# A change to a kernel

A Trainium2 kernel in raw Bass. Each change is traced through the code before it is run; then its result is given, and at the end why.

## The inputs

From the reference program:

~~~python
D_MODEL = 1024
BATCH = 1
SEQ = 512
DEPTH = 2
CHUNK = 64
N_MIXERS = 2
POOL_WINDOWS = (2, 4, 8, 16)
N_POOL_GROUPS = len(POOL_WINDOWS)
POOL_GROUP_DIM = D_MODEL // N_POOL_GROUPS
SGU_BLOCK = 128
SGU_GROUPS = 4
SGU_DIM = D_MODEL
SGU_GROUP_DIM = SGU_DIM // SGU_GROUPS
N_MEM = 256
MEM_HEADS = 4
MEM_HEAD_DIM = D_MODEL // MEM_HEADS
D_FF = 4 * D_MODEL
EPS = 1e-6
N_A_LAYERS = (DEPTH + 1) // 2
N_B_LAYERS = DEPTH // 2
kernel_name = "hybrid_pool_sgu_memory_trunk"
_drawn_inputs = setup_inputs
def setup_inputs(seed: int = 0) -> dict:
    key = jax.random.key(seed)
    ks = jax.random.split(key, 24)
    f32 = jnp.float32
    def nrm(k, shape, scale):
        return jax.random.normal(k, shape, f32) * scale
    def gain(k, shape):
        return 1.0 + 0.05 * jax.random.normal(k, shape, f32)
    out_scale = 0.5
    return {
        "x": jax.random.normal(ks[0], (BATCH, SEQ, D_MODEL), f32),
        "mem": jax.random.normal(ks[1], (BATCH, N_MEM, D_MODEL), f32),
        "norm_mix_g": gain(ks[2], (DEPTH, D_MODEL)),
        "norm_mem_g": gain(ks[3], (DEPTH, D_MODEL)),
        "norm_memkv_g": gain(ks[4], (DEPTH, D_MODEL)),
        "norm_ffn_g": gain(ks[5], (DEPTH, D_MODEL)),
        "final_norm_g": gain(ks[6], (D_MODEL,)),
        "pool_w": nrm(ks[7], (N_A_LAYERS, N_POOL_GROUPS, POOL_GROUP_DIM, POOL_GROUP_DIM), POOL_GROUP_DIM ** -0.5),
        "pool_scale": 0.5 + 0.05 * jax.random.normal(ks[8], (N_A_LAYERS, D_MODEL), f32),
        "sgu_w_in": nrm(ks[9], (N_B_LAYERS, D_MODEL, 2 * SGU_DIM), D_MODEL ** -0.5),
        "sgu_ln_g": gain(ks[10], (N_B_LAYERS, SGU_DIM)),
        "sgu_ln_b": nrm(ks[11], (N_B_LAYERS, SGU_DIM), 0.02),
        "sgu_w_s": nrm(ks[12], (N_B_LAYERS, SGU_GROUPS, SGU_BLOCK, SGU_BLOCK), 0.5 * SGU_BLOCK ** -0.5),
        "sgu_b_s": gain(ks[13], (N_B_LAYERS, SGU_GROUPS, SGU_BLOCK)),
        "sgu_w_out": nrm(ks[14], (N_B_LAYERS, SGU_DIM, D_MODEL), out_scale * SGU_DIM ** -0.5),
        "mem_w_q": nrm(ks[15], (DEPTH, D_MODEL, D_MODEL), D_MODEL ** -0.5),
        "mem_w_kv": nrm(ks[16], (DEPTH, D_MODEL, 2 * D_MODEL), D_MODEL ** -0.5),
        "mem_w_o": nrm(ks[17], (DEPTH, D_MODEL, D_MODEL), out_scale * D_MODEL ** -0.5),
        "ffn_w1": nrm(ks[18], (DEPTH, D_MODEL, D_FF), D_MODEL ** -0.5),
        "ffn_w2": nrm(ks[19], (DEPTH, D_FF, D_MODEL), out_scale * D_FF ** -0.5),
    }
def setup_inputs(seed=0):
    import zlib
    import numpy as np
    out = dict(_drawn_inputs(seed))
    spreads = {}
    factors = {'norm_mem_g': 8.0, 'norm_memkv_g': 8.0, 'sgu_ln_g': 8.0, 'sgu_ln_b': 8.0, 'sgu_b_s': 4.402}
    for name, (base, spread) in spreads.items():
        noise = np.random.default_rng([zlib.crc32(name.encode()), seed]).standard_normal(out[name].shape)
        drawn = base * np.exp(spread * noise) if base else spread * noise
        out[name] = __import__('jax').numpy.asarray(drawn.astype(out[name].dtype))
    for name, factor in factors.items():
        out[name] = (out[name] * factor).astype(out[name].dtype)
    return out
~~~

## The kernel

This version passes the check below. Parts that the changes do not touch are left out, as marked.

~~~python
import numpy as np
import concourse.bass as bass
from concourse import mybir
F32 = mybir.dt.float32
F32R = mybir.dt.float32r
ALU = mybir.AluOpType
ACT = mybir.ActivationFunctionType
AX_X = mybir.AxisListType.X
P = 128
D = 1024
S = 512
NMEM = 256
# ... lines 13 to 16 left out
ST = S // P
NT = NMEM // P
FB = FF // D
# ... lines 20 to 24 left out
RING = 4
AHEAD = RING - 1
BANKS = 8
WARM = 18
MEM_PIECES = ((0, 2), (2, 4), (4, 8))
# ... lines 30 to 49 stand in the diff
MLP = len(MLP_STEPS)
PARTS = (("k0", 8), ("v0", 4), ("pool", 2), ("v0b", 4), ("q0", 8), ("o0", 8), ("f0", MLP),
         ("sv", 8), ("su", 8), ("k1", 8), ("v1", 8), ("so", 8), ("q1", 8), ("o1", 8), ("f1", MLP))
CHUNKS = sum(n for _, n in PARTS)
QUARTERS = ("11", "12", "21", "22")
STAGE = {"P1": ("sum", 0), "P5": ("sum", 1), "P6": ("sum", 2), "P4": ("sum", 3), "P3": ("22", 0), "P7": ("22", 1),
         "P2": ("21", 0)}
SUM_BUFFER = {"sum": 0, "22": 2, "21": 4}
ADDS = {"P1": ("sum", "12"), "P5": ("sum", "22"), "P3": ("22", "12"), "P6": ("sum", "21")}
REFILLS = {"P2": "21", "P7": "22", "P4": "11"}
PAIR_X, PAIR_A, PAIR_Y, PAIR_E = 0, 2, 4, 6
ROWS_PAIR = {"P1": PAIR_X, "P6": PAIR_X, "P7": PAIR_X, "P4": PAIR_X, "P2": PAIR_Y, "P5": PAIR_Y, "P3": PAIR_Y}
# ... lines 62 to 73 stand in the diff
    return LAST_SLOTS[p] if b == FB - 1 else (len(ORDER) * b + ORDER.index(p)) % 3
def slot_before(b, p):
    order = [(a, q) for a in range(FB) for q in ORDER]
    for a, q in reversed(order[:order.index((b, p))]):
# ... lines 78 to 81 left out
    at, base = 0, {}
# ... lines 83 to 87 left out
    at, raw, table = 0, 0, []
# ... lines 89 to 97 left out
class Numbers:
    def __init__(self):
        self.bank = {}
# ... lines 101 to 115 left out
    def add(self, key, *kinds, at=None):
        maps = {"bank": self.bank, "ready": self.ready, "hi": self.hi, "lo": self.lo, "z": self.z}
        for kind in kinds:
            if kind == "bank":
                p = self.next if at is None else at
                if at is None:
                    self.next = (p + 1) % BANKS
                self.phys[key], self.prev[key] = p, self.user.get(p, -1) + 1
                self.user[p] = self.count["bank"]
            maps[kind][key] = self.count[kind]
            self.count[kind] += 1
# ... lines 127 to 142 left out
    def row_chunk(self, name, i, nt, *kinds, at=None):
        if i % 4 < 3:
            self.used[self.chunk[name] + i] = self.count["ready"]
            self.count["ready"] += 1
        else:
            for t in range(nt):
                r = i // 4 * nt + t
                self.add((name, r), "bank", "ready", *kinds, at=at and at[r])
            self.used[self.chunk[name] + i] = self.count["ready"] - 1
    def walk(self):
# ... lines 153 to 167 left out
        for part in range(2):
            self.kv_chunk("v0", 4 + part, None)
            for m in range(4 * part, 4 * part + 4):
                self.add(("pool", m), "bank", "ready", at=m % 4)
        self.tiles("xg_mem0", KT, "hi", "lo")
        for i in range(6, KT):
# ... lines 174 to 183 stand in the diff
        self.next = 2
        self.tiles("ws", 1, "hi", "lo")
# ... lines 186 to 191 left out
        self.tiles("sp", 8, "bank", "ready", "z", "hi", "lo")
# ... lines 193 to 220 left out
                self.tiles(f"s{l}{h - 1}", 2, "bank", "ready")
# ... lines 222 to 232 left out
    def mlp_order(self, l):
# ... lines 234 to 237 left out
        for j, step in enumerate(MLP_STEPS):
# ... lines 239 to 244 left out
            if (l,) + step == (0, "D", FB - 1, "P4", 1):
                for m in range(4, 8):
                    self.add(("xt", m), "ready")
            if (l,) + step == (1, "D", FB - 1, "P4", 0):
                self.add(("last", 0), "ready")
                continue
            self.add((f,) + step, "ready")
            self.used[base + j] = self.count["ready"] - 1
        for p in ("P1", "P7", "P2", "P5", "P3", "P6", "P4"):
# ... lines 254 to 268 stand in the diff
    C = chunk_bases()
    N = Numbers()
    FIRST_SLOT = nc.sbuf_base + (-nc.sbuf_base) % 64
    place = [FIRST_SLOT]
    def at(offset, name, shape, dt=F32):
# ... lines 274 to 278 left out
    KB = 1024
# ... lines 280 to 289 left out
    y_rows = at(b_off + tile_bytes, "y_rows", [P, ST, D])
# ... lines 291 to 293 left out
    w_hi = at(region(RING * 4 * KB), "w_hi", [P, RING, 1024], F32R)
    w_lo = at(region(RING * 4 * KB), "w_lo", [P, RING, 1024], F32R)
# ... lines 296 to 301 left out
    up_22 = at(kv_off, "up_22", [P, 2, 1024])
# ... lines 303 to 331 left out
    xs = {"P1": quarter_tiles(a_off, "xs_a11"), "P2": quarter_tiles(a_off + 8 * KB, "xs_a12"),
          "P5": quarter_tiles(a_off + 16 * KB, "xs_s1"), "P6": quarter_tiles(a_off + 24 * KB, "xs_s2"),
          "P3": quarter_tiles(q_off, "xs_s4"), "P7": quarter_tiles(q_off + 8 * KB, "xs_s3"),
          "P4": quarter_tiles(p_off, "xs_a22")}
    slots = [quarter_tiles(b_off, "slot_0"), quarter_tiles(b_off + 8 * KB, "slot_1"), quarter_tiles(p_off + 8 * KB, "slot_2")]
    a11 = at(band_off, "a11", [P, 4, NMEM])
    a12 = at(x_off, "a12", [P, 4, NMEM])
    a22 = at(x_off + 4 * KB, "a22", [P, 4, NMEM])
# ... lines 340 to 342 left out
    kept_p5 = at(sq_off, "kept_p5", [P, 4, NMEM])
    xs_s3 = at(z_off, "xs_s3", [P, 4, NMEM])
    last_s2 = at(z_off, "last_s2", [P, 4, NMEM])
    staged = [at(a_off + 16 * KB + 4 * KB * i, f"staged_{i}", [P, 2, 512]) for i in range(3)]
# ... lines 347 to 376 left out
    r2 = at(region(64), "r2", [P, ST])
    negative_r2 = at(region(64), "negative_r2", [P, ST])
    assert place[0] <= nc.sbuf_usable_end, (place[0], nc.sbuf_usable_end)
    psum = nc.alloc_psum_tensor("psum", [P, BANKS, S], F32)
    def sem(name):
        return nc.alloc_semaphore(name)
    w_loaded = [sem(f"w_loaded{i}") for i in range(RING)]
# ... lines 384 to 391 left out
    whi_ready = sem("whi_ready")
    wlo_ready = sem("wlo_ready")
# ... lines 394 to 426 left out
    lastsq_ready = sem("lastsq_ready")
    scaled_ready = sem("scaled_ready")
    lastbias_ready = sem("lastbias_ready")
    quarter_loaded = [sem(f"quarter_loaded{i}") for i in range(6)]
    quarter_added = [sem(f"quarter_added{i}") for i in range(4)]
    up_loaded = [sem(f"up_loaded{i}") for i in range(6)]
    up_added = [sem(f"up_added{i}") for i in range(4)]
    gained_ready = sem("gained_ready")
    xs_step = sem("xs_step")
    rows_taken = sem("rows_taken")
# ... lines 437 to 442 left out
    h_ready = sem("h_ready")
# ... lines 444 to 450 stand in the diff
    lastr_ready = sem("lastr_ready")
    def gain(name, m):
        i = GAINS.index(name) * 8 + m
# ... lines 454 to 466 left out
    def step(l, kind, b, p, h):
        return C[f"f{l}"] + STEP_AT[kind, b, p, h]
    def mlp_step(c):
        for l in range(2):
            if C[f"f{l}"] <= c < C[f"f{l}"] + MLP:
                return (l,) + MLP_STEPS[c - C[f"f{l}"]]
# ... lines 473 to 479 stand in the diff
    KEPT = ("P1", "P5", "P3", "P4")
    SUMS = ("P2", "P6", "P7")
    def kept_count(l, b, p):
        return 4 * (FB * l + b) + KEPT.index(p) + 1
    def sum_count(l, b, p):
        return 3 * (FB * l + b) + SUMS.index(p) + 1
# ... lines 486 to 488 left out
        return 4 * (FB * l + b) + i
# ... lines 490 to 497 stand in the diff
        return y_rows[:, 2 * i:2 * i + 2, COLS[j]]
    assert first_raw(0) % RING == first_raw(1) % RING
    with nc.Block() as block:
        @block.sync
        def _(sp):
            def load(c, slot):
                sp.dma_start(w_raw[:, slot, :], weights[c]).then_inc(w_loaded[slot], 16)
# ... lines 505 to 511 stand in the diff
                    quarter(l, kind, b + 1, REFILLS[p], half)
            def mem_piece(i):
                k = slice(*MEM_PIECES[i])
                sp.dma_start(mem0_raw[:, k, :], mem_t[:, k, :]).then_inc(mem_loaded[i], 16)
            def x_half(half):
                k = slice(KT // 2 * half, KT // 2 * (half + 1))
                sp.dma_start(x[:, k, :], x_t[:, k, :]).then_inc(x_loaded[half], 16)
            def rows_half(half):
                t = slice(ST // 2 * half, ST // 2 * (half + 1))
                sp.dma_start(x_tok[:, t, :], x_rows[:, t, :]).then_inc(rows_loaded[half], 16)
            def next_load(r):
                sp.wait_ge(wlo_ready, N.split[r - RING] + 1)
# ... lines 524 to 542 left out
            def mlp_loads(l):
                sp.wait_ge(psum_ready, N.ready[f"pv{l}{HEADS - 1}", 1] + 1)
# ... lines 545 to 548 left out
                for i, name in enumerate(("11", "21")):
                    for half in range(2):
                        sp.wait_ge(wlo_ready, N.split[first_raw(l) + 2 * i + half - RING] + 1)
                        quarter(l, "U", 0, name, half)
                sp.wait_ge(lo_ready, N.lo[f"xs{l}", "P4"] + 1)
                for half in range(2):
                    quarter(l, "D", 0, "11", half)
                refill(l, "U", 0, "P4")
                refill(l, "U", 0, "P2")
# ... lines 558 to 568 stand in the diff
            r = first_raw(0)
            for i, p in enumerate(("P4", "P2")):
                for half in range(2):
                    sp.wait_ge(wlo_ready, step(0, "U", FB - 1, p, half) + 1)
                    load(r + 2 * i + half, (r + 2 * i + half) % RING)
            for r in range(first_raw(0) + RING, first_raw(1)):
                next_load(r)
            mlp_loads(1)
            for t in range(2):
                sp.wait_ge(out_ready[(3, 0)[t]], 1)
                sp.dma_start(out[1 - t], out_rows[:, 1 - t, :]).then_inc(out_stored, 16)
            for t in range(2, ST):
                sp.wait_ge(out_ready[1], t - 1)
                sp.dma_start(out[t, :, COLS[0]], out_rows[:, t, COLS[0]]).then_inc(out_stored, 16)
            sp.wait_ge(out_stored, 16 * (2 + 2 * 2))
        @block.scalar
        def _(act):
            def hi_weights(c):
# ... lines 587 to 589 left out
                if c >= RING:
                    act.wait_ge(psum_ready, N.used[c - RING] + 1)
                act.wait_ge(w_loaded[r % RING], 16 * (r // RING + 1))
                act.activation(w_hi[:, slot, :], w_raw[:, r % RING, :], ACT.Copy, scale=row_gain(c)).then_inc(whi_ready, 1)
            def hi_quarter(c):
                l, kind, b, p, half = mlp_step(c)
                part, added = STAGE[p]
                i = SUM_BUFFER[part] + half
                loaded, adds = (up_loaded, up_added) if kind == "U" else (quarter_loaded, quarter_added)
                act.wait_ge(psum_ready, N.used[c - RING] + 1)
                if added == 0:
                    act.wait_ge(loaded[i], 16 * (FB * l + b + 1))
# ... lines 602 to 608 stand in the diff
                else:
                    hi_weights(c)
            def hi_ahead(l, kind, b, p, half):
                hi_any(step(l, kind, b, p, half) + AHEAD)
            def hi(dst, src, scale=1.0):
                act.activation(dst, src, ACT.Copy, scale=scale).then_inc(hi_ready, 1)
# ... lines 615 to 657 left out
            act.activation(band_hi[:, :, 0, 0:PAD], band_raw[:, :, BAND:], ACT.Copy).then_inc(edge_hi_ready, 1)
# ... lines 659 to 695 left out
            def attention(l, stat):
# ... lines 697 to 725 left out
                for m in range(8):
# ... lines 727 to 730 left out
                    act.activation(xg[:, m, :], x[:, m, :], ACT.Copy, scale=gain(f"ffn{l}", m)).then_inc(gained_ready, 1)
# ... lines 732 to 736 left out
            def mlp(l):
                def ahead(kind, b, p, half):
                    hi_ahead(l, kind, b, p, half)
                def keep(b, p, tile, at, half=None):
                    act.wait_ge(psum_ready, N.ready[f"f{l}", "U", b, p, 1 if half is None else half] + 1)
                    if half is None:
                        act.activation(wide(tile), pair(at), ACT.Copy).then_inc(kept_ready, 1)
                    else:
                        act.activation(wide(tile)[:, half], psum[:, at + half, :], ACT.Copy).then_inc(
                            kept_ready if half else kept_half, 1)
# ... lines 747 to 753 left out
                def squared(b, i, tile, ready=None):
                    if ready is not None:
                        act.wait_ge(sum_ready, sum_count(l, b, ready))
                        act.activation(tile[:], tile[:], ACT.Relu, scale=1.0 if ready == "P2" else -1.0).then_inc(relu_ready, 1)
                    act.wait_ge(relu_ready, 3 * (FB * l + b) + i + 1)
                    act.activation(tile[:], tile[:], ACT.Square).then_inc(h_ready, 1)
                def last_quarter(b):
# ... lines 761 to 764 left out
                    act.activation(wide(a21), pair(PAIR_A), ACT.Relu).then_inc(kept_ready, 1)
                    act.wait_ge(kept_ready, kept_count(l, b, "P4"))
                    act.activation(a21[:], a21[:], ACT.Square).then_inc(h_ready, 1)
                def operand(b, p, src, h=None, summed=None):
                    if h is not None:
                        act.wait_ge(h_ready, h_count(l, b, h))
                    if summed is not None:
                        act.wait_ge(s_step, s_count(l, b, summed))
                    before = slot_before(b, p)
                    if before is not None:
                        a, q = before
                        act.wait_ge(psum_ready, N.ready[f"f{l}", "D", a, q, 1] + 1)
                    hi(slots[slot_of(b, p)][0][:], src[:])
                def stage(i):
                    b, p = STAGED[i]
                    scale = negative_r2 if p == "P5" else r2
                    for t in range(2):
                        if p == "P5" and t == 0:
                            act.wait_ge(tile_ready, 2 * l + 1)
                        else:
                            act.wait_ge(psum_ready, N.ready[f"f{l}", "D", b, p, 1] + 1)
                        row = 2 * ROWS_PART[p][0] + t
                        act.activation(staged[i][:, t, :], psum[:, rows_pair(b, p) + t, :], ACT.Copy,
                                       scale=scale[:, row:row + 1]).then_inc(staged_ready, 1)
                def rows_tile(n):
                    act.wait_ge(psum_ready, N.ready["xy", l, n] + 1)
                    act.activation(y_rows[:, n // 2, COLS[n % 2]], psum[:, (4, 5, 6, 7)[n % 4], :], ACT.Copy).then_inc(rows_taken, 1)
# ... lines 792 to 799 left out
                keep_p1(0)
# ... lines 801 to 809 stand in the diff
                operand(0, "P1", a11, h=0)
# ... lines 811 to 825 left out
                for b in range(FB - 1):
# ... lines 827 to 868 left out
                    squared(c, 2, a22, "P7")
# ... lines 870 to 874 left out
                ahead("D", b, "P6", 0)
# ... lines 876 to 903 stand in the diff
                ahead("D", b, "P3", 0)
                ahead("D", b, "P3", 1)
                operand(b, "P7", a21, summed=4)
                ahead("D", b, "P6", 0)
                ahead("D", b, "P6", 1)
                operand(b, "P4", a22, h=2)
# ... lines 910 to 913 left out
            def last_rows():
# ... lines 915 to 948 left out
                for t in range(2, ST):
                    scaled_out(t, COLS[1], out_ready[2])
                    act.wait_ge(out_ready[2], t - 1)
                    act.dma_start(out[t, :, COLS[1]], out_rows[:, t, COLS[1]]).then_inc(out_stored, 16)
# ... lines 953 to 955 left out
                hi_residual_tile(("xt", m), "mix1", m)
# ... lines 957 to 968 left out
            for i in range(8):
# ... lines 970 to 976 left out
                if i % 4 == 3:
                    for t in range(ST):
                        r = i // 4 * 4 + t
                        act.wait_ge(psum_ready, N.ready["sv", r] + 1)
# ... lines 981 to 1023 left out
        def _(dve):
            def lo_weights(c):
# ... lines 1026 to 1028 left out
                dve.wait_ge(whi_ready, c + 1)
                g = row_gain(c)
                if isinstance(g, float):
                    dve.tensor_tensor(w_lo[:, slot, :], w_raw[:, raw, :], w_hi[:, slot, :].bitcast(F32),
                                      ALU.subtract).then_inc(wlo_ready, 1)
                else:
                    dve.scalar_tensor_tensor(out=w_lo[:, slot, :], in0=w_raw[:, raw, :], scalar=g,
                                             in1=w_hi[:, slot, :].bitcast(F32), op0=ALU.mult,
                                             op1=ALU.subtract).then_inc(wlo_ready, 1)
            def lo_any(c):
                if mlp_step(c) is None:
                    lo_weights(c)
# ... lines 1041 to 1047 stand in the diff
            def lo(n, dst, src, hi_part):
                dve.wait_ge(hi_ready, n + 1)
# ... lines 1050 to 1057 left out
            def reciprocal_root(out_ap, sd_ap, value, nt, ready):
                def step(ins):
                    root_steps[0] += 1
                    ins.then_inc(root_step, 1)
                    dve.wait_ge(root_step, root_steps[0])
# ... lines 1063 to 1172 left out
            for part in range(2):
# ... lines 1174 to 1180 left out
                dve.wait_ge(taken, N.bank["pool", 4 * part + 3] + 1)
# ... lines 1182 to 1245 left out
            def gained(i, j, after):
                dve.wait_ge(rows_read, read_count(1, FB - 1, after))
                dve.tensor_tensor(out_rows[:, 2 * i:2 * i + 2, COLS[j]], y_part(i, j),
                                  last_gain[:, None, COLS[j]].broadcast_to([P, 2, 512]), ALU.mult).then_inc(scaled_ready, 1)
            def mlp(l, stat, norm):
                def ahead(kind, b, p, half):
                    lo_ahead(l, kind, b, p, half)
# ... lines 1253 to 1261 left out
                def up_sum(b, p, tile, before, added, kept_tile, kept_p, half=None):
# ... lines 1263 to 1267 left out
                    if half is None:
                        dve.tensor_tensor(wide(tile), pair(added), wide(kept_tile), ALU.add).then_inc(sum_ready, 1)
# ... lines 1270 to 1276 left out
                def c22(b, half=None):
                    up_sum(b, "P7", a22, "P4", PAIR_A, kept_p5, "P5", half)
                def operand(b, p, src):
                    hi_part, lo_part = slots[slot_of(b, p)]
                    lo(N.hi[f"f{l}", b, p], lo_part[:], src[:], hi_part[:]).then_inc(lo_ready, 1)
                def sum_s1(b):
# ... lines 1283 to 1286 left out
                    dve.tensor_tensor(s1[:], a22[:], a21[:], ALU.subtract).then_inc(s_step, 1)
# ... lines 1288 to 1297 left out
                def sum_s3(b):
                    dve.wait_ge(s_step, s_count(l, b, 1))
                    dve.tensor_tensor(a21[:], a11[:], a21[:], ALU.subtract).then_inc(s_step, 1)
                def sum_s2(b):
                    part_done(b, "P1")
                    dve.wait_ge(s_step, s_count(l, b, 2))
                    dve.scalar_tensor_tensor(out=a11[:], in0=s1[:], scalar=-1.0, in1=a11[:], op0=ALU.mult,
                                             op1=ALU.subtract).then_inc(s_step, 1)
                def sum_s4(b):
                    part_done(b, "P2")
                    dve.wait_ge(s_step, s_count(l, b, 3))
                    dve.scalar_tensor_tensor(out=a12[:], in0=a12[:], scalar=-1.0, in1=a11[:], op0=ALU.mult,
                                             op1=ALU.subtract).then_inc(s_step, 1)
                def read(b, p, tile_waits=False):
# ... lines 1312 to 1322 stand in the diff
                        dve.wait_ge(rows_read, read_count(l, b - 1, before))
                    else:
                        dve.wait_ge(rows_taken, 8 * (l + 1))
                    scale = r2 if p in ("P1", "P2", "P4") else negative_r2
                    for t in range(2):
                        if tile_waits and t == 0:
                            dve.wait_ge(tile_ready, 2 * l + ("P5", "P7").index(p) + 1)
                        else:
                            dve.wait_ge(psum_ready, N.ready[f"f{l}", "D", b, p, 1] + 1)
                        y = y_rows[:, 2 * i + t, COLS[j]]
                        dve.scalar_tensor_tensor(out=y, in0=psum[:, rows_pair(b, p) + t, :], scalar=scale[:, 2 * i + t:2 * i + t + 1],
                                                 in1=y, op0=ALU.mult, op1=ALU.add).then_inc(rows_read, 1)
                def row_scales():
# ... lines 1336 to 1339 left out
                    dve.reciprocal(r2[:], mean_sq[:]).then_inc(r2_step, 1)
                    dve.wait_ge(r2_step, 2 * l + 1)
                    dve.tensor_scalar(negative_r2[:], r2[:], -1.0, None, ALU.mult).then_inc(r2_step, 1)
# ... lines 1343 to 1382 left out
                for b in range(FB - 1):
# ... lines 1384 to 1433 left out
                    read(b, "P4")
# ... lines 1435 to 1438 left out
                ahead("D", b, "P6", 0)
# ... lines 1440 to 1467 stand in the diff
                ahead("D", b, "P3", 1)
                read(b, "P3")
                operand(b, "P7", a21)
                ahead("D", b, "P6", 0)
                ahead("D", b, "P6", 1)
                read(b, "P6")
                operand(b, "P4", a22)
# ... lines 1475 to 1480 left out
                read(b, "P7", tile_waits=True)
                if l == 0:
                    ahead("D", b, "P7", 1)
                    part_done(b, "P7")
                    tile_copied("xt", 4)
                    tile_copied("xt", 5)
                    for m in (4, 5):
                        dve.wait_ge(taken, N.bank["xt", m] + 1)
                        lo_residual("xg_sgu", "mix1", m)
                    tile_copied("xt", 6)
                    tile_copied("xt", 7)
# ... lines 1492 to 1496 left out
            def last_rows():
                b = FB - 1
                def row_scale(first, n):
# ... lines 1500 to 1504 left out
                    dve.wait_ge(lastsd_ready, first + n)
# ... lines 1506 to 1514 stand in the diff
                    dve.scalar_tensor_tensor(out=out_rows[:, t, COLS[0]], in0=y_rows[:, t, COLS[0]], scalar=last_r[:, t:t + 1],
                                             in1=last_gain[:, COLS[0]], op0=ALU.mult, op1=ALU.mult).then_inc(out_ready[1], 1)
# ... lines 1517 to 1533 left out
            for i in range(8):
                lo_weights(C["sv"] + i + AHEAD)
                if i == 0:
                    for m in range(4):
                        tile_copied("xt", m)
                        dve.wait_ge(taken, N.bank["xt", m] + 1)
# ... lines 1540 to 1549 left out
            dve.wait_ge(taken, N.bank['sv', 7] + 1)
# ... lines 1551 to 1575 left out
            for m in range(8):
# ... lines 1577 to 1584 left out
                if m >= 1:
                    lo(N.hi["sp", m - 1], b_lo[:, m - 1, :], sq[:, (m - 1) % 2, :], b_hi[:, m - 1, :]).then_inc(lo_ready, 1)
            lo_weights(C["k1"] + RING + 1)
            lo(N.hi["sp", 7], b_lo[:, 7, :], sq[:, 1, :], b_hi[:, 7, :]).then_inc(lo_ready, 1)
# ... lines 1589 to 1606 left out
        def _(pool):
            steps = [0]
            def sum_squares(key, first=0, end=KT):
                for m in range(first, end):
                    pool.wait_ge(taken, N.bank[key, m] + 1)
                    if steps[0]:
                        pool.wait_ge(ssq_step, steps[0])
# ... lines 1614 to 1616 left out
                    if m:
                        pool.wait_ge(ssq_step, steps[0])
# ... lines 1619 to 1631 left out
                    pool.tensor_tensor(ssq[:], ssq[:], x_sq[:, m, :], ALU.add).then_inc(ssq_step, 1)
            steps[0] = KT
            def add_quarters(l, kind, b, p):
                part, name = ADDS[p]
                source, added = (up_d, up_added) if kind == "U" else (down_d, quarter_added)
# ... lines 1637 to 1643 stand in the diff
                part = ROWS_PART[p]
                pool.wait_ge(rows_read, read_count(l, FB - 2, {"P4": "P7", "P1": "P2", "P5": "P7"}[p]))
# ... lines 1646 to 1652 stand in the diff
                for b in range(FB):
                    for p in ("P1", "P5", "P3", "P6"):
# ... lines 1655 to 1667 left out
            for i, m in enumerate(GATE_ORDER):
# ... lines 1669 to 1671 left out
                else:
                    pool.wait_ge(ssq_step, steps[0])
# ... lines 1674 to 1682 left out
            for m in range(8):
                pool.wait_ge(taken, N.bank["sp", m] + 1)
                if m >= 2:
                    pool.wait_ge(lo_ready, N.lo["sp", m - 2] + 1)
                pool.tensor_tensor(sq[:, m % 2, :], z[:, N.z["sp", m] % 2, :], u[:, m, :], ALU.mult).then_inc(gated_ready, 1)
# ... lines 1688 to 1693 left out
        def _(pe):
# ... lines 1695 to 1709 left out
            def tile_of(c, key, m_hi, m_lo, need=None):
                pe.wait_ge(wlo_ready, c + 1)
# ... lines 1712 to 1719 left out
            def gate_rows(half):
                for quarter in range(4):
                    c = C["sv"] + 4 * half + quarter
                    pe.wait_ge(wlo_ready, c + 1)
# ... lines 1724 to 1739 left out
            def sums(key, nt, norm=None, squares=None):
# ... lines 1741 to 1743 left out
                for t in range(nt):
                    added = ssq if squares is None else squares[:, 0, :]
# ... lines 1746 to 1758 left out
            def kv_chunk(c, name, k, m_hi, m_lo):
                pe.wait_ge(wlo_ready, c + 1)
# ... lines 1761 to 1792 left out
            for n in range(8):
                key, t = ("y", n), n // 2
                c = C["pool"] + n % 2
                pe.wait_ge(wlo_ready, c + 1)
# ... lines 1797 to 1835 left out
            def attention(l, stat, norm):
# ... lines 1837 to 1873 left out
                def out_part(m, first, end):
                    c = C[f"o{l}"] + m
                    if first == 0:
                        pe.wait_ge(wlo_ready, c + 1)
# ... lines 1878 to 1906 left out
            def mlp(l, stat, norm):
                def up(b, p, half):
                    c = step(l, "U", b, p, half)
                    pe.wait_ge(wlo_ready, c + 1)
                    h, lw = (w[:, c % RING, :].rearrange("p (k n) -> p k n", k=4) for w in (w_hi, w_lo))
                    x_hi, x_lo = xs[p]
                    fresh = p in ("P1", "P2", "P5")
# ... lines 1914 to 1921 left out
                def down(b, p, kp, fresh=False, tiles=(0, 1), tile_waits=None, waited=rows_read):
                    c = step(l, "D", b, p, kp)
                    pe.wait_ge(wlo_ready, c + 1)
# ... lines 1925 to 1945 left out
                def kept_done(b, p):
                    pe.wait_ge(kept_ready, kept_count(l, b, p))
# ... lines 1948 to 1954 left out
                def down_product(b, p, fresh=False):
                    for kp in range(2):
                        down(b, p, kp, fresh).then_inc(psum_ready, 1)
# ... lines 1958 to 1998 left out
                for b in range(FB - 1):
# ... lines 2000 to 2035 left out
                    down_product(b, "P4")
                    sum_done(c, "P7")
                    up_product(c, "P4")
                kept_done(c, "P1")
                up_product(c, "P6")
                read_done(b, "P1")
                down_product(b, "P6")
                sum_done(c, "P6")
                up_product(c, "P7")
# ... lines 2045 to 2064 stand in the diff
                down_product(b, "P7")
                waits = [read_count(l, b, "P7", t) for t in range(2)]
# ... lines 2067 to 2073 stand in the diff
                    for t in range(2):
                        down(b, "P4", 0, tiles=(t,), tile_waits=waits)
                        down(b, "P4", 1, tiles=(t,)).then_inc(psum_ready, 1)
            def tiles_from_rows(first):
                for m in range(first, first + 4):
                    wait_bank(("xt", m))
                    for t in range(ST):
                        last = pe.transpose(bank(("xt", m))[:, t * P:(t + 1) * P], y_rows[:, t, m * P:(m + 1) * P], ident[:])
# ... lines 2082 to 2097 left out
            for m in range(8):
                wait_bank(("sp", m))
# ... lines 2100 to 2175 left out
~~~

## The check

Each version is built for the chip and then run in the instruction-level simulator with its race detector on. The run must end, and the outputs must be finite and agree with the reference within bounds. A version can fail by a data race, a semaphore race, a deadlock, NaN or inf, wrong values, a read of memory that it has not written, or a refusal by the build. The simulator fills memory that was never written with NaN and refuses most reads of bytes that still belong to an earlier tile. The race detector takes semaphore waits and drains, with what follows from them, as order. Queue order serves between TensorE's matmuls and transposes, except in the row-tile case below; on another engine it does not order a compute instruction's write after an earlier compute instruction's read, whatever the distance. It also counts as data races, when nothing orders them, two engines on one PSUM bank and 32-partition quadrant, reads included; two matmuls from different row tiles of one tiling mode into one bank and quadrant; and two Pool instructions in which different Q7 cores both read or both write the same 16 partitions, the cores being counted from each operand's start partition. A wait on an engine's compute instruction covers its earlier compute instructions. Most reads of SBUF or PSUM bytes last written under another tensor's name are refused, padding included.

## Change 1, to the kernel above

~~~diff
--- before.py
+++ after.py
@@ -30,20 +30,21 @@
 BAND = P + PAD
 GAINS = ("mix0", "mix1", "mem0", "mem1", "kv0", "kv1", "ffn0", "ffn1", "final", "pool_scale")
 ORDER = ("P1", "P2", "P5", "P3", "P6", "P7", "P4")
-LAST_DOWN = (("P2", 0), ("P1", 0), ("P1", 1), ("P5", 0), ("P5", 1), ("P3", 0), ("P3", 1), ("P6", 0), ("P6", 1),
+LAST_DOWN = (("P2", 0), ("P5", 0), ("P5", 1), ("P3", 0), ("P3", 1), ("P6", 0), ("P6", 1),
              ("P2", 1), ("P7", 0), ("P7", 1), ("P4", 0), ("P4", 1))
-LAST_UPS = (("D", "P1"), ("U", "P1"), ("D", "P2"), ("U", "P2"), ("D", "P5"), ("U", "P5"), ("D", "P3"), ("U", "P3"),
-            ("U", "P6"), ("D", "P6"), ("U", "P7"), ("D", "P7"), ("U", "P4"), ("D", "P4"))
+LAST_UPS = tuple((kind, FB - 2 + (kind == "U"), p) for p in ("P1", "P2", "P5", "P3") for kind in "DU") + (
+    ("U", FB - 1, "P6"), ("D", FB - 2, "P6"), ("U", FB - 1, "P7"), ("D", FB - 2, "P7"), ("D", FB - 1, "P1"),
+    ("U", FB - 1, "P4"), ("D", FB - 2, "P4"))
 READS = {b: ("P1", "P2", "P5", "P3", "P6", "P7", "P4") for b in range(FB - 2)}
 READS[FB - 2] = ("P1", "P2", "P5", "P3", "P6", "P7")
 READS[FB - 1] = ("P3", "P6", "P2", "P7", "P4")
-STAGED = ((FB - 2, "P4"), (FB - 1, "P1"), (FB - 1, "P5"))
+STAGED = ((FB - 1, "P1"), (FB - 2, "P4"), (FB - 1, "P5"))
 def mlp_steps():
     steps = [("U", 0, p, h) for p in ORDER for h in range(2)]
     for b in range(FB - 2):
         for p in ORDER:
             steps += [("D", b, p, h) for h in range(2)] + [("U", b + 1, p, h) for h in range(2)]
-    steps += [(kind, FB - 2 + (kind == "U"), p, h) for kind, p in LAST_UPS for h in range(2)]
+    steps += [(kind, b, p, h) for kind, b, p in LAST_UPS for h in range(2)]
     return tuple(steps + [("D", FB - 1, p, h) for p, h in LAST_DOWN])
 MLP_STEPS = mlp_steps()
 STEP_AT = {step: j for j, step in enumerate(MLP_STEPS)}
@@ -62,12 +63,12 @@
 UPS_PAIR = {"P1": PAIR_A, "P6": PAIR_A, "P7": PAIR_A, "P4": PAIR_A, "P2": PAIR_E, "P5": PAIR_E, "P3": PAIR_E}
 ROWS_PART = {"P1": (0, 0), "P2": (0, 0), "P5": (1, 1), "P3": (0, 1), "P6": (0, 1), "P7": (1, 1), "P4": (1, 0)}
 PART_BEFORE = {"P1": "P2", "P2": "P1", "P5": "P7", "P3": "P6", "P6": "P3", "P7": "P5", "P4": "P4"}
-LAST_SLOTS = {"P2": 0, "P5": 1, "P1": 2, "P3": 2, "P6": 1, "P7": 2, "P4": 1}
+LAST_SLOTS = {"P1": 0, "P2": 1, "P5": 0, "P3": 2, "P6": 0, "P7": 2, "P4": 0}
 GATE_ORDER = (4, 5, 6, 7, 0, 1, 2, 3)
 def rows_pair(b, p):
     if b < FB - 1:
         return ROWS_PAIR[p]
-    return {PAIR_X: PAIR_A, PAIR_Y: PAIR_E if p == "P2" else PAIR_Y}[ROWS_PAIR[p]]
+    return {PAIR_X: PAIR_E, PAIR_Y: PAIR_A if p == "P2" else PAIR_Y}[ROWS_PAIR[p]]
 def ups_pair(b, p):
     return PAIR_X if b == 0 and p in ("P5", "P3") else UPS_PAIR[p]
 def slot_of(b, p):
@@ -174,10 +175,10 @@
             self.kv_chunk("v0", i, (4, 5, 6, 7), "hi")
         self.attention_and_mlp(0)
         for m in range(4):
-            self.add(("xt", m), "bank", at=(4, 5, 2, 3)[m])
+            self.add(("xt", m), "bank", at=4 + m)
         self.add("stat_sgu", "bank", at=4)
         for i in range(8):
-            self.row_chunk("sv", i, ST, at=(0, 1, 6, 7, 5, 2, 3, 4))
+            self.row_chunk("sv", i, ST, at=(0, 1, 2, 3, 5, 6, 7, 4))
             if i == 0:
                 for m in range(4):
                     self.add(("xt", m), "ready")
@@ -254,15 +255,15 @@
             self.add((xs, p), "hi", "lo")
         for b in range(-1, FB):
             if b >= 0:
-                for p in ("P5", "P3", "P6", "P7", "P4") if b < FB - 1 else ("P5", "P1", "P3", "P6", "P7", "P4"):
+                for p in ("P5", "P3", "P6", "P7", "P4"):
                     self.add((f, b, p), "hi", "lo")
             if b < FB - 1:
-                for p in ("P1", "P2") if b < FB - 2 else ("P2",):
+                for p in ("P1", "P2"):
                     self.add((f, b + 1, p), "hi", "lo")
         self.user.clear()
         if l == 0:
             for m in range(4, 8):
-                self.add(("xt", m), "bank", at=(6, 7, 0, 1)[m - 4])
+                self.add(("xt", m), "bank", at=m - 4)
             for m in GATE_ORDER:
                 self.add(("xg_sgu", m), "hi", "lo")
 def trunk_kernel(nc, x_t, x_rows, mem_t, weights, up_d, down_d, gains_d, ws_t, bs_d, lng_d, lnb_d, ident_d, band_d, last_gain_d, out):
@@ -444,7 +445,7 @@
     s_step = sem("s_step")
     rows_read = sem("rows_read")
     staged_ready = sem("staged_ready")
-    rows_added = sem("rows_added")
+    rows_added = [sem(f"rows_added{i}") for i in range(len(STAGED))]
     tile_ready = sem("tile_ready")
     lasty_ready = sem("lasty_ready")
     lastsd_ready = sem("lastsd_ready")
@@ -473,7 +474,9 @@
         return None
     def first_raw(l):
         return N.raw[C[f"o{l}"] + 7] + 1
-    def buffer(kind, i):
+    def buffer(kind, b, i):
+        if (kind, b) == ("D", FB - 1) and i < 2:
+            return up_22[:, i, :]
         if kind == "D":
             return w_sum[:, i, :]
         return up_22[:, i - 2, :] if i // 2 == 1 else w_raw[:, (first_raw(0) + (i if i < 2 else i - 2)) % RING, :]
@@ -490,8 +493,6 @@
     def read_count(l, b, p, t=1):
         before = sum(2 * len(READS[a]) for a in range(b)) + l * sum(2 * len(order) for order in READS.values())
         return before + 2 * READS[b].index(p) + t + 1
-    def added_count(l, i):
-        return 16 * (3 * l + i + 1)
     TOK = (slice(0, NMEM), slice(NMEM, S))
     COLS = (slice(0, 512), slice(512, 1024))
     def y_part(i, j):
@@ -505,7 +506,7 @@
             def quarter(l, kind, b, name, half):
                 i = SUM_BUFFER["sum" if name == "11" else name] + half
                 source, loaded = (up_d, up_loaded) if kind == "U" else (down_d, quarter_loaded)
-                sp.dma_start(buffer(kind, i), source[FB * l + b, 2 * QUARTERS.index(name) + half]).then_inc(loaded[i], 16)
+                sp.dma_start(buffer(kind, b, i), source[FB * l + b, 2 * QUARTERS.index(name) + half]).then_inc(loaded[i], 16)
             def refill(l, kind, b, p):
                 for half in range(2):
                     sp.wait_ge(wlo_ready, step(l, kind, b, p, half) + 1)
@@ -558,11 +559,15 @@
                 for half in range(2):
                     quarter(l, "D", 0, "22", half)
                 refill(l, "U", 0, "P7")
-                for b in range(FB - 1):
+                for b in range(FB - 2):
                     for p in ("P2", "P7", "P4"):
                         refill(l, "D", b, p)
-                        if b + 1 < FB - 1:
-                            refill(l, "U", b + 1, p)
+                        refill(l, "U", b + 1, p)
+                refill(l, "D", FB - 2, "P2")
+                for half in range(2):
+                    sp.wait_ge(wlo_ready, step(l, "U", FB - 1, "P7", half) + 1)
+                    quarter(l, "D", FB - 1, "11", half)
+                refill(l, "D", FB - 2, "P7")
             for r in range(12, first_raw(0)):
                 next_load(r)
             mlp_loads(0)
@@ -602,7 +607,7 @@
                 else:
                     sums = 3 if part == "sum" else 1
                     act.wait_ge(adds[i], 16 * (sums * (FB * l + b) + added))
-                act.activation(w_hi[:, c % RING, :], buffer(kind, i), ACT.Copy).then_inc(whi_ready, 1)
+                act.activation(w_hi[:, c % RING, :], buffer(kind, b, i), ACT.Copy).then_inc(whi_ready, 1)
             def hi_any(c):
                 if mlp_step(c) is not None:
                     hi_quarter(c)
@@ -801,9 +806,9 @@
                 ahead("U", 0, "P2", 1)
                 hi(xs["P6"][0][:], xg[:, 0:4, TOK[0]])
                 ahead("U", 0, "P5", 0)
+                keep(0, "P5", kept_p5, PAIR_X, half=0)
                 hi(xs["P4"][0][:], xg[:, 4:8, TOK[1]])
                 ahead("U", 0, "P5", 1)
-                keep(0, "P5", kept_p5, PAIR_X, half=0)
                 squared(0, 0, a11, "P2")
                 ahead("U", 0, "P3", 0)
                 keep(0, "P5", kept_p5, PAIR_X, half=1)
@@ -876,28 +881,28 @@
                 ahead("D", b, "P6", 1)
                 squared(c, 1, a12, "P6")
                 ahead("U", c, "P7", 0)
-                operand(c, "P2", a12, h=1)
+                operand(c, "P1", a11, h=0)
                 ahead("U", c, "P7", 1)
-                squared(c, 2, a22, "P7")
                 ahead("D", b, "P7", 0)
                 ahead("D", b, "P7", 1)
+                squared(c, 2, a22, "P7")
+                ahead("D", c, "P1", 0)
+                operand(c, "P2", a12, h=1)
+                ahead("D", c, "P1", 1)
                 ahead("U", c, "P4", 0)
+                stage(0)
                 ahead("U", c, "P4", 1)
                 ahead("D", b, "P4", 0)
                 last_quarter(c)
                 ahead("D", b, "P4", 1)
                 operand(c, "P5", s1, summed=1)
-                operand(c, "P1", a11, h=0)
                 b = FB - 1
                 ahead("D", b, "P2", 0)
-                stage(0)
-                ahead("D", b, "P1", 0)
-                ahead("D", b, "P1", 1)
+                stage(1)
                 operand(b, "P3", a12, summed=3)
                 ahead("D", b, "P5", 0)
                 if l:
                     act.dma_start(last_gain[:], last_gain_d.partition_broadcast(P)).then_inc(gain_loaded, 16)
-                stage(1)
                 ahead("D", b, "P5", 1)
                 stage(2)
                 operand(b, "P6", last_s2, summed=2)
@@ -1041,7 +1046,7 @@
                     return
                 l, kind, b, p, half = mlp_step(c)
                 dve.wait_ge(whi_ready, c + 1)
-                dve.tensor_tensor(w_lo[:, c % RING, :], buffer(kind, SUM_BUFFER[STAGE[p][0]] + half),
+                dve.tensor_tensor(w_lo[:, c % RING, :], buffer(kind, b, SUM_BUFFER[STAGE[p][0]] + half),
                                   w_hi[:, c % RING, :].bitcast(F32), ALU.subtract).then_inc(wlo_ready, 1)
             def lo_ahead(l, kind, b, p, half):
                 lo_any(step(l, kind, b, p, half) + AHEAD)
@@ -1312,11 +1317,11 @@
                     i, j = ROWS_PART[p]
                     before = PART_BEFORE[p]
                     if (b, p) == (FB - 1, "P2"):
-                        dve.wait_ge(rows_added, added_count(l, 1))
+                        dve.wait_ge(rows_added[0], 16 * (l + 1))
                     elif (b, p) == (FB - 1, "P7"):
-                        dve.wait_ge(rows_added, added_count(l, 2))
+                        dve.wait_ge(rows_added[2], 16 * (l + 1))
                     elif (b, p) == (FB - 1, "P4"):
-                        dve.wait_ge(rows_added, added_count(l, 0))
+                        dve.wait_ge(rows_added[1], 16 * (l + 1))
                     elif before in READS[b][:READS[b].index(p)]:
                         dve.wait_ge(rows_read, read_count(l, b, before))
                     elif b:
@@ -1440,28 +1445,28 @@
                 ahead("D", b, "P6", 1)
                 ahead("U", c, "P7", 0)
                 read(b, "P6")
+                operand(c, "P1", a11)
+                ahead("U", c, "P7", 1)
+                ahead("D", b, "P7", 0)
+                c22(c)
+                ahead("D", b, "P7", 1)
+                ahead("D", c, "P1", 0)
+                read(b, "P7")
                 operand(c, "P2", a12)
-                ahead("U", c, "P7", 1)
-                c22(c)
-                ahead("D", b, "P7", 0)
-                ahead("D", b, "P7", 1)
+                ahead("D", c, "P1", 1)
                 ahead("U", c, "P4", 0)
-                read(b, "P7")
                 ahead("U", c, "P4", 1)
                 ahead("D", b, "P4", 0)
                 sum_s1(c)
                 ahead("D", b, "P4", 1)
                 last_sum_s2(c)
                 operand(c, "P5", s1)
-                operand(c, "P1", a11)
                 b = FB - 1
                 ahead("D", b, "P2", 0)
                 last_sum_s4(b)
-                ahead("D", b, "P1", 0)
-                ahead("D", b, "P1", 1)
                 operand(b, "P3", a12)
+                ahead("D", b, "P5", 0)
                 sum_s3(b)
-                ahead("D", b, "P5", 0)
                 ahead("D", b, "P5", 1)
                 operand(b, "P6", last_s2)
                 ahead("D", b, "P3", 0)
@@ -1506,9 +1511,9 @@
                     reciprocal_root(last_r[:, rows], last_sd[:, rows], last_ms[:, rows], n, lastr_ready)
                 def last_sum(t, ready):
                     if t == 2:
-                        dve.wait_ge(rows_added, added_count(1, 0))
+                        dve.wait_ge(rows_added[1], 32)
                     dve.wait_ge(psum_ready, ready + 1)
-                    dve.scalar_tensor_tensor(out=y_rows[:, t, COLS[0]], in0=psum[:, PAIR_A + t - 2, :], scalar=r2[:, t:t + 1],
+                    dve.scalar_tensor_tensor(out=y_rows[:, t, COLS[0]], in0=psum[:, PAIR_E + t - 2, :], scalar=r2[:, t:t + 1],
                                              in1=y_rows[:, t, COLS[0]], op0=ALU.mult, op1=ALU.add).then_inc(lasty_ready, 1)
                 def first_columns(t, n):
                     dve.wait_ge(lastr_ready, n)
@@ -1637,7 +1642,7 @@
                 for half in range(2):
                     i = SUM_BUFFER[part] + half
                     pool.wait_ge(wlo_ready, step(l, kind, b, p, half) + 1)
-                    pool.dma_start(buffer(kind, i), source[FB * l + b, 2 * QUARTERS.index(name) + half],
+                    pool.dma_start(buffer(kind, b, i), source[FB * l + b, 2 * QUARTERS.index(name) + half],
                                    accum_op=ALU.add).then_inc(added[i], 16)
             def add_staged(l, i):
                 b, p = STAGED[i]
@@ -1646,7 +1651,7 @@
                 if p == "P4":
                     pool.wait_ge(rows_read, read_count(l, FB - 3, "P4"))
                 pool.wait_ge(staged_ready, 2 * (3 * l + i) + 2)
-                pool.dma_start(y_part(*part), staged[i][:], accum_op=ALU.add).then_inc(rows_added, 16)
+                pool.dma_start(y_part(*part), staged[i][:], accum_op=ALU.add).then_inc(rows_added[i], 16)
             def mlp(l):
                 for p in ("P5", "P3", "P6"):
                     add_quarters(l, "U", 0, p)
@@ -2045,20 +2050,20 @@
                 read_done(b, "P6")
                 down_product(b, "P7")
                 sum_done(c, "P7")
+                kept_done(c, "P3")
+                down_product(c, "P1", fresh=True)
                 up_product(c, "P4")
                 read_done(b, "P7")
                 down_product(b, "P4")
                 b = FB - 1
-                kept_done(b, "P3")
+                kept_done(b, "P4")
                 down(b, "P2", 0, fresh=True).then_inc(psum_ready, 1)
-                kept_done(b, "P4")
-                down_product(b, "P1", fresh=True)
                 read_done(b - 1, "P3")
                 down_product(b, "P5", fresh=True)
                 waits = [6 * l + 4 + t + 1 for t in range(2)]
                 down(b, "P3", 0, tile_waits=waits, waited=staged_ready).then_inc(psum_ready, 1)
                 down(b, "P3", 1).then_inc(psum_ready, 1)
-                pe.wait_ge(staged_ready, 6 * l + 4)
+                pe.wait_ge(staged_ready, 6 * l + 2)
                 down_product(b, "P6")
                 down(b, "P2", 1).then_inc(psum_ready, 1)
                 read_done(b, "P6")
@@ -2067,7 +2072,7 @@
                 if l == 0:
                     down(b, "P4", 0, tile_waits=waits).then_inc(psum_ready, 1)
                     read_done(b, "P7")
-                    pe.wait_ge(staged_ready, 2)
+                    pe.wait_ge(staged_ready, 4)
                     tiles_from_rows(4)
                     down(b, "P4", 1).then_inc(psum_ready, 1)
                 else:
~~~

### Trace

1. Hunks in order.
- Step tables: D(3,P1) moves ahead of U(3,P4) (FB is 4); STAGED becomes P1(3), P4(2), P5(3).
- LAST_SLOTS, rows_pair: last-block P1/P6/P7/P4 go to banks 6,7, P2 to 4,5.
- Numbers: xt 0..3 at banks 4..7, xt 4..7 at 0..3, sv banks permuted; operand order becomes (3,P1),(3,P2),(3,P5).
- `rows_added` becomes three semaphores; `added_count` goes.
- `buffer` takes b: D in block 3 with i<2 uses `up_22` instead of `w_sum`.
- sync: D(3) "11" loads after U(3,P7); refills are regrouped.
- ACT, DVE and PE bodies are reordered; ACT moves one `keep`; `last_sum` reads PAIR_E; Pool passes b and increments `rows_added[i]`.

2. Step table. LAST_UPS grows from 28 to 30 steps and LAST_DOWN shrinks from 14 to 12, so MLP is unchanged. The tail is U70 U71 D70 D71 P10 P11 U40 U41 D40 D41 P20 P50 P51 P30 P31 P60 P61 P21 P70 P71 P40 P41. The ACT and DVE `ahead` calls follow it, each three chunks on: U71 prepares P10, P10 prepares U41, P11 prepares D40. PE issues the same order.

3. Slots. In block 2, slot is (14+index)%3: P1 2, P2 0, P5 1, P3 2, P6 0, P7 1, P4 2. Block 3's P1 takes slot 0 after P6(2), P2 slot 1 after P7(2), P3 slot 2 after P4(2); P5, P6 and P4 follow P1, P5 and P6 in slot 0, and P7 follows P3. `slot_before` finds each, and ACT waits on its `psum_ready`. DVE's lo waits on hi. Operand order on both engines is P1, P2, P5, matching Numbers.

4. PSUM. Does D(3,P1) in banks 6,7 overwrite U(3,P3)? `kept_done(c, "P3")` precedes it. P2 in banks 4,5 follows `sum_done(c, "P7")` and `kept_done(b, "P4")`. P6 adds to P1 in 6,7 after `pe.wait_ge(staged_ready, 6 * l + 2)`, which is stage 0's two increments. P3 waits for 6l+5 and 6l+6, stage 2's. The xt 4..7 transposes take banks 0..3: `staged_ready` 4 covers stage 1's reads of 0,1, and `read_done(b, "P7")` is later than read P3 of 2,3. xt 0..3 use 4..7; their input y_rows needs read P4, though that wait stands in left-out lines. sv takes 0..3 first, the banks of xt 4..7.

5. Staging. staged_0 lies over xs P5 hi; stage(0) waits for D(3,P1,1), which PE issues after U(3,P5) and U(3,P6). P1 feeds part (0,0), read by P2 after `rows_added[0]`; P5 feeds (1,1), read by P7 after index 2; P4 feeds (1,0), read after index 1. Each semaphore gets 16 per layer against 16*(l+1), or 32 in `last_sum`. These agree.

6. Deadlock on the new order. ACT `operand(c, "P1", a11, h=0)` needs D(2,P6,1), whose weights and inputs are already prepared. P10's load waits on lo of U(3,P7,0), also earlier. DVE finishes c22 before ACT's `squared(c, 2, a22, "P7")` needs it. ACT's stage(0) needs P11, which PE can run since both weight halves and P1's lo are done. The moved `keep(0, "P5", ..., half=0)` waits only on the U P5 half that precedes it. No cycle shows in printed lines.

7. up_22 as D buffer. The last U reader of up_22[half] is U(3,P7,half); sync waits on its wlo before loading. P5, P6 and P4 of block 3 find their sums there through the b argument on ACT, DVE and Pool. Whether `last_gain` or `out_rows` shares kv_off stands in left-out lines.

8. Counting `quarter_added`. Block 2 and block 3 now use different sum buffers, but `added[i]` still indexes the same semaphore: i is 0 or 1 for both. Pool's `add_quarters` is: `pool.wait_ge(wlo_ready, step(l, kind, b, p, half) + 1)`, then the accumulating DMA `.then_inc(added[i], 16)`. No wait on an earlier add stands in it.
For l=0, half 0: adds of block 2 bring `quarter_added[0]` from 96 to 112 (P1), 128 (P5) and 144 (P6). ACT's hi of D(2,P4) waits `16 * (sums * (FB * l + b) + added)` = 16*(3*2+3) = 144.

9. Can a different increment supply those 16? The add for (3,P1) also increments `quarter_added[0]` by 16. It is released by wlo of D(3,P1,0), step P10, which now precedes D40 in the table. Before the change D(2,P4) came ahead of D(3,P1), so ACT's wait at 144 stood before the P1 add was released.
Now the path is: wlo D(2,P6) releases the P6 add into w_sum; ACT and DVE convert U7, D7 and P10. D7 uses "22" and its own semaphores; of the load and add semaphores, P10 waits only on `quarter_loaded[0]`. Neither waits for the P6 add. Wlo of P10 then releases the P1 add into up_22 while the P6 add may still be in flight.
From 128, either DMA's 16, or a mixture of both DMAs' partial increments, reaches 144. Half 1 and layer 1 repeat it.

10. Does the Pool queue order the two adds? The Trainium skill's DMA page says two DMAs through the same engine and queue do not complete in order, and that with two DMAs sharing one semaphore a count can fill from the later one's early completions. Issue order on Pool therefore does not close it. Pool's mlp body is partly left out, but printed `add_quarters` has no completion wait, and the consumer that would order the P6 add is D40, behind P10 in program order on ACT. A left-out Pool wait could still order the two, so this is not wholly sealed.
If the wait passes early, ACT reads w_sum while the P6 accumulate writes it: the same fault as a data race.

11. Other shared counts. `quarter_loaded[0]` at block 3 needs 16*(4l+4); block 2's load was consumed at D(2,P1), long before the U(3,P7) release. U adds use `up_added`, whose block order is unchanged. "22" adds keep their old order. Splitting `rows_added` separates exactly this hazard there, while `quarter_added` stays shared.

12. Weighing. Banks, slots, operands and counts otherwise agree. The fault met first is the wait for the third add of block 2, which block 3's first add can now meet. The forecast is a semaphore race on `quarter_added[0]` and `[1]`; the doubt is whether same-queue Pool DMAs count as ordered in the detector, or an unseen Pool wait stands between them.

Verdict before the run: it fails with a semaphore race (chance of passing: 30 in 100).

### Result

The version failed with a semaphore race.

~~~text
SemaphoreRace: Activation (I-1321) waits for semaphore $165 quarter_added0 >= 144, which can be met by Pool (I-4575) (incremented it to 144) and also by Pool (I-4579) (incremented it to 160): on hardware the wait may pass after either.
~~~

## Trying a fix

Steps 8 to 10 found this. Activation's I-1321 waits for 144 on quarter_added0. Pool's I-4575 is block 2's P6 add and I-4579 is block 3's P1 add. The repair must complete the first add before issuing the second, for both halves and both layers.

~~~diff
--- before.py
+++ after.py
@@ -1643,4 +1643,6 @@
                     i = SUM_BUFFER[part] + half
                     pool.wait_ge(wlo_ready, step(l, kind, b, p, half) + 1)
+                    if (kind, b, p) == ("D", FB - 1, "P1"):
+                        pool.wait_ge(added[i], 16 * 3 * (FB * l + b))
                     pool.dma_start(buffer(kind, b, i), source[FB * l + b, 2 * QUARTERS.index(name) + half],
                                    accum_op=ALU.add).then_inc(added[i], 16)
~~~

Pool now waits for 144 in layer 0 and 336 in layer 1, on each half, before the P1 add. That add's increments are then ordered after those which the wait for D(2,P4) counts. The awaited P6 add is already issued and depends on no later Pool work, so no new cycle appears. The doubt is a second fault in left-out lines, above all the life of up_22 at kv_off. Chance of passing: 77 in 100.

The patched version passed the check.

The patched version passed the check and was not run on a chip. The pass confirms that Pool's wait closes the race and that up_22 as the buffer brought no fault the check sees. That the earlier add is "already issued" rests on left-out lines of Pool's body and is likely from the ids. The patch cures the fault and gives up the overlap of two adds into different buffers. A separate semaphore for block 3's sums, with recounted waits, would keep that overlap, so it is too strict to say that the repair must complete the first add before issuing the second.

## Why change 1 failed

The rule is on the DMA page of the Trainium skill: where two DMAs in flight share a semaphore, the later one's increments can fill the count of a wait for the earlier one. Before the change the program order protected these lines: D(2,P4) stood ahead of D(3,P1), so ACT's wait came before the step that releases the next add. A chip would be harmed too: ACT could read `w_sum` before the P6 accumulate has landed (not run).

The trace in hindsight. The forecast was right, by the right cause; steps 8 to 10 decided it, and their counts hold. Step 11's "separates exactly this hazard there, while `quarter_added` stays shared" holds.

Steps 1 and 4 misname banks: `PAIR_A` is 2 and `PAIR_Y` is 4, so block 3's P2 stands in banks 2,3, not 4,5, and read P3 is of 4,5, not 2,3. The read of 2,3 is read P2, which `READS` also puts before P7, so step 4's conclusion about the xt 4..7 transposes stands.

Steps 4 and 7 left y_rows' wait and the sharing of kv_off to left-out lines; the patched version's pass shows no fault at either. Steps 10 and 12 left open an unseen Pool wait and whether queue order counts; the message settles that neither orders the later add's increment against the wait.

To carry over. When a reorder lets a later DMA start before an earlier wait on the same semaphore, recount whether the later increment can meet the earlier value, even if the two DMAs write different buffers. It cannot do harm if it is ordered after the wait, or after the increments that the wait counts.
